# A change to a kernel

A Trainium2 kernel in raw Bass for eight cores. Each change is traced through the code before it is run; then its result is given, and at the end why.

## The inputs

From the reference program:

~~~python
D_MODEL = 1024
BATCH = 4
SEQ = 4096
DEPTH = 1
PLE_DIM = 256
HEAD_DIM = 64
DILATED_CFG = ((128, 1), (512, 4), (2048, 16))
N_GROUPS = 3
HEADS_PER_GROUP = 8
ATT_HEADS = N_GROUPS * HEADS_PER_GROUP
ATT_QKV = ATT_HEADS * HEAD_DIM
ATT_OUT = HEADS_PER_GROUP * HEAD_DIM
ROT_DIM = HEAD_DIM // 4
ROPE_THETA = 500000.0
GLA_HEADS = 4
GLA_DK = 128
GLA_DV = 256
GLA_KEY = GLA_HEADS * GLA_DK
GLA_VAL = GLA_HEADS * GLA_DV
GLA_GATE_RANK = 16
GLA_TAU = 16.0
GLA_CHUNK = 64
EPS = 1e-6
IN_SPLITS = (ATT_QKV, ATT_QKV, ATT_QKV, ATT_OUT,
             GLA_KEY, GLA_KEY, GLA_VAL, GLA_GATE_RANK, GLA_VAL,
             D_MODEL, D_MODEL)
IN_COLS = sum(IN_SPLITS)
def setup_inputs(seed: int = 0) -> dict:
    key = jax.random.key(seed)
    ks = jax.random.split(key, 18)
    f32 = jnp.float32
    def nrm(k, shape, fan_in):
        return jax.random.normal(k, shape, f32) * (fan_in ** -0.5)
    def gain(k, shape):
        return 1.0 + 0.1 * jax.random.normal(k, shape, f32)
    return {
        "x": jax.random.normal(ks[0], (BATCH, SEQ, D_MODEL), f32),
        "p": jax.random.normal(ks[1], (DEPTH, BATCH, SEQ, PLE_DIM), f32),
        "positions": jnp.broadcast_to(jnp.arange(SEQ, dtype=jnp.int32), (BATCH, SEQ)),
        "norm_g": gain(ks[2], (DEPTH, D_MODEL)),
        "w_in": nrm(ks[3], (DEPTH, D_MODEL, IN_COLS), D_MODEL),
        "qk_norm_q": gain(ks[4], (DEPTH, HEAD_DIM)),
        "qk_norm_k": gain(ks[5], (DEPTH, HEAD_DIM)),
        "gla_gate_w2": nrm(ks[6], (DEPTH, GLA_GATE_RANK, GLA_KEY), GLA_GATE_RANK),
        "gla_gate_b": 0.1 * jax.random.normal(ks[7], (DEPTH, GLA_KEY), f32),
        "gla_norm_g": gain(ks[8], (DEPTH, GLA_DV)),
        "w_att_proj": nrm(ks[9], (DEPTH, ATT_OUT, D_MODEL), ATT_OUT),
        "w_gla_proj": nrm(ks[10], (DEPTH, GLA_VAL, D_MODEL), GLA_VAL),
        "w_out": nrm(ks[11], (DEPTH, D_MODEL, D_MODEL), D_MODEL),
        "ple_norm_g": gain(ks[12], (DEPTH, D_MODEL)),
        "w_ple_gate": nrm(ks[13], (DEPTH, D_MODEL, D_MODEL), D_MODEL),
        "w_ple": nrm(ks[14], (DEPTH, PLE_DIM, D_MODEL), PLE_DIM),
    }
~~~

## The kernel

This version passes the check below. Parts that the changes do not touch are left out, as marked.

~~~python
import numpy as np
import ml_dtypes
import concourse.bass as bass
import concourse.mybir as mybir
from concourse.bass_utils import run_bass_kernel_spmd
F32 = mybir.dt.float32
BF16 = mybir.dt.bfloat16
I32 = mybir.dt.int32
AF = mybir.ActivationFunctionType
ALU = mybir.AluOpType
AX = mybir.AxisListType
NPBF = ml_dtypes.bfloat16
# ... lines 13 to 16 left out
C_QA, C_KA, C_VA, C_ZA, C_QG, C_KG, C_VG, C_GLR, C_ZG, C_GA, C_GB = (
# ... lines 18 to 57 left out
        groups.append(lst)
    return groups, NB
GRP, NB = _schedule()
ALLB = [b for g in GRP for b in g]
NTILE = ALLB[-1].qt + 1
OWN_THROUGH = [sum(1 for b in ALLB[:i + 1] if not b.halo) for i in range(NB)]
FREED_BY = {}
for _b in ALLB:
    FREED_BY[_b.kt] = ("k_free", _b.n + 1)
    FREED_BY[_b.vt] = ("v_free", _b.n + 1)
    if not _b.halo:
        FREED_BY[_b.qt] = ("q_free", _b.m + 1)
TILE_DONE = [FREED_BY[_t] for _b in ALLB for _t in ([_b.kt] if _b.halo else [_b.kt, _b.qt])]
GROUP_START = [0, len(GRP[0]), len(GRP[0]) + len(GRP[1]), NB]
def iterations():
    for i in range(NB + 4):
        a = ALLB[i] if i < NB else None
        b = ALLB[i - 2] if 0 <= i - 2 < NB else None
        c = ALLB[i - 3] if 0 <= i - 3 < NB and not ALLB[i - 3].halo else None
        e = ALLB[i - 4] if i - 4 >= GROUP_START[2] and not ALLB[i - 4].halo else None
        yield i, a, b, c, e
def group_columns(g):
    if g < 2:
        gi = GROUPS[g + 1][1]
# ... lines 82 to 88 stand in the diff
X_USES = [sum(1 for p in range(t + 1) if x_slot(p) == x_slot(t)) for t in range(32)]
class Memory:
    def __init__(self, nc):
        self.nc = nc
        self.count = 0
        self.dram(nc)
        self.sbuf()
        self.banks = [nc.alloc_psum_tensor("bank%d" % i, [128, 512], F32).ap() for i in range(8)]
        self.bankb = [b.bitcast(BF16) for b in self.banks]
    def dram(self, nc):
        def din(name, shape, dt):
            return nc.dram_tensor(name, list(shape), dt, kind="ExternalInput").ap()
        self.xs = din("xs", [4096, D], F32)
        self.posb = din("posb", [128, NB], I32)
        self.invf = din("invf", [128, 8], F32)
        self.pT_d = din("pT", [256, T], F32)
        self.cbf_d = din("cbf", [128, 13 * 128], BF16)
        self.trif_d = din("trif", [128, 128], F32)
        self.ng_d = din("ng", [128, D], F32)
        self.png_d = din("png", [128, D], F32)
        self.gq_d = din("gqb", [128, 64], F32)
        self.gk_d = din("gkb", [128, 64], F32)
        self.gqk_d = din("gqk", [128, 2], F32)
        self.gn_d = din("gnb", [128, 256], F32)
# ... lines 113 to 132 left out
    def ring(self, name, n, shape, dt):
        return [self.alloc(name, shape, dt) for _ in range(n)]
    def sbuf(self):
        self.top = 16512
        self.cbf = self.alloc("cbf", [128, 13 * 128], BF16)
        self.ident = self.cbf[:, 0:128]
        self.tri = self.cbf[:, 4 * 128:5 * 128]
        self.mask4 = self.cbf[:, 5 * 128:9 * 128]
        self.mask4h = self.cbf[:, 9 * 128:13 * 128]
        dead = self.top
        self.trif = self.alloc("trif", [128, 128], F32)
        self.gqb = self.alloc("gqb", [128, 64], F32)
        self.gkb = self.alloc("gkb", [128, 64], F32)
        self.gnb = self.alloc("gnb", [128, 256], F32)
# ... lines 147 to 150 left out
        self.gqk = self.alloc("gqk", [128, 2], F32)
# ... lines 152 to 190 left out
    def sbuf_gla(self, tables, base):
        first = self.wbuf[0].rearrange("p c n -> p (c n)")
        second = self.wbuf[1].rearrange("p c n -> p (c n)")
        self.Wkg = second[:, 0:4096].rearrange("p (c n) -> p c n", c=8)
        self.Wqg = second[:, 4096:8192].rearrange("p (c n) -> p c n", c=8)
        self.ktT = [second[:, 8192 + k * 512:8192 + (k + 1) * 512] for k in range(8)]
        self.Wvg = self.uaT.rearrange("p c t -> p (c t)").rearrange("p (c n) -> p c n", c=8)
        self.top = tables
        self.xg = [first[:, k * 1024:(k + 1) * 1024] for k in range(12)] + self.ring("xg", 4, [128, D], BF16)
# ... lines 200 to 204 left out
        self.ek = self.ring("ek", 2, [128, 512], F32)
        self.glr = self.alloc("glr", [128, 512], BF16)
        self.w2s = self.alloc("w2s", [128, 512], BF16)
        self.ktk4 = self.ring("ktk", 2, [128, 4, 4, 128], BF16)
# ... lines 209 to 211 left out
        qt = self.alloc("qtT", [128, 8, 4, 128], BF16)
        self.qtT = [qt[:, k] for k in range(8)]
        self.xn = [qt[:, 2 * k:2 * k + 2].rearrange("p a i t -> p (a i t)") for k in (2, 3)]
# ... lines 215 to 220 left out
        self.dec = self.alloc("dec", [128, 4, 16], F32)
        self.ss1 = self.alloc("ssx", [128, 32], F32)
        self.nr = self.ring("nr", 5, [128, 4], F32)
        self.ss3 = self.alloc("ss", [128, 4], F32)
        self.Sb = [late[:, k] for k in range(2)]
        self.vg = [vg[:, k] for k in range(2)]
        self.ubb = [ubb[:, k] for k in range(2)]
        self.GT = [am[:, k] for k in range(2)]
        self.am = [g.rearrange("p (h t) -> p h t", t=128) for g in self.GT]
        self.ktk = [self.ktk4[k // 4][:, k % 4] for k in range(8)]
        flats = [x.rearrange("p a b -> p (a b)") for x in (late, ubb, vg)] + [self.ktk4[1].rearrange("p i h t -> p (i h t)")]
        self.kd4 = [x.rearrange("p (i f) -> p i f", f=512) for x in flats]
        self.kd = [[k[:, i] for i in range(4)] for k in self.kd4]
        self.xt += [ubst.rearrange("p a c t -> p (a c t)").bitcast(F32), self.U.rearrange("p h e -> p (h e)")]
        self.top = self.xbase + 24576
        self.posi = self.alloc("posi", [128, NB], I32)
        self.posf = self.alloc("posf", [128, NB], F32)
        self.invt = self.alloc("invt", [128, 8], F32)
        self.ang = self.alloc("ang", [128, NB, 8], F32)
        self.angr = self.ring("angr", 2, [128, NB, 8], F32)
        self.kf = self.alloc("kf", [128, NB, 8], F32)
        self.sinT = self.alloc("sinT", [128, NB, 8], F32)
        self.cosT = self.alloc("cosT", [128, NB, 8], F32)
        assert self.top <= self.xbase + 24576 + 16384
# ... lines 245 to 251 stand in the diff
    def sbuf_merge(self, base, limit):
        self.Wzg = self.wbuf[1][:, :, 0:1024]
        self.Wza = self.wbuf[1][:, :, 1024:1536]
        self.ubT = self.hTh.rearrange("p c t -> p (c t)").rearrange("p (j c t) -> p j c t", c=8, t=128)
        self.top = base
        self.wfc = self.ring("wfc", 3, [128, 28, 128], BF16)
        self.sg = self.ring("sg", 2, [128, 512], F32)
        self.y1 = self.ring("yb", 2, [128, 512], F32)
        self.merge_top = self.top
        assert self.top <= limit
        self.top = limit
        self.sz = self.ring("sz", 2, [128, 512], F32)
        self.top = limit
        self.yT = self.alloc("yT", [128, 8, T], BF16)
        self.Wo = self.alloc("Wo", [128, 8, 1024], BF16)
        self.Wpg = self.alloc("Wpg", [128, 8, 1024], BF16)
        self.Wpl = self.alloc("Wpl", [128, 2, 1024], BF16)
        self.pTb.append(self.alloc("pTb", [128, T], BF16))
    def ubtok(self, c, tg):
        return self.ubT[:, 4 * tg:4 * tg + 4, c, :]
    def sbuf_final(self, base, limit):
        first = self.hTo.rearrange("p c t -> p (c t)").bitcast(F32)
        second = self.hTh.rearrange("p c t -> p (c t)").bitcast(F32)
        self.x1 = [(first if J < 8 else second)[:, (J % 8) * 1024:(J % 8 + 1) * 1024] for J in range(NT)]
        third = self.uaT.rearrange("p c t -> p (c t)")
        self.top = base
        fourth = self.alloc("xnT", [128, 8192], BF16)
        self.xnT = [(third if J < 8 else fourth)[:, (J % 8) * 1024:(J % 8 + 1) * 1024].rearrange("p (c t) -> p c t", t=128)
                    for J in range(NT)]
        self.o5 = self.ring("of", 2, [128, D], F32)
        self.xn5 = self.ring("xm", 2, [128, D], BF16)
        assert self.top <= self.merge_top
        self.top = self.merge_top
        self.xt5 = self.ring("xr", 3, [128, D], F32)
        self.pngb = self.alloc("pngb", [128, D], F32)
        self.junk5 = self.alloc("junk", [128, D], BF16)
        self.ss5 = self.alloc("ss", [128, NT], F32)
        self.sg5 = self.xt5[0:2]
        assert self.top <= limit, (self.top, limit)
    def hsrc(self, L0, n, step, c):
# ... lines 292 to 305 stand in the diff
    "xr_in0", "xr_in1", "xr_in2", "o_mm", "x1", "f_sq", "f_root", "f_rec", "xm",
    "xnT_in0", "xnT_in1", "ple_mm", "pg_mm", "sg5", "sg5m", "of", "out_st0", "out_st1",
)
def sp_program(nc, m, s):
    sp_gla(nc, m, s)
    sp_attention(nc, m, s)
    sp_final(nc, m, s)
def sp_gla(nc, m, s):
    sp = nc.sync
    def x_load(t):
        j = X_ORDER[t]
        if X_BEFORE[t] is not None:
            sp.wait_ge(s["xn"], X_BEFORE[t] + 1)
        sp.dma_start(out=m.xt[x_slot(t)], in_=m.xs[j * 128:(j + 1) * 128, :]).then_inc(s["x_in%d" % x_slot(t)], 16)
    def x_columns(t):
        sp.wait_ge(s["xn"], t + 1)
        if t >= 18:
            sp.wait_ge(s["hT_in%d" % (t % 2)], 16 * ((t - 16) // 2))
        sp.dma_start_transpose(out=m.hT_of(t), in_=m.xn_of(t)).then_inc(s["hT_in%d" % (t % 2)], 16)
# ... lines 325 to 338 stand in the diff
        for n in range(32):
            if X_BEFORE[n] == t:
                x_load(n)
    x_load(0)
    sp.dma_start(out=m.ident, in_=m.cbf_d[:, 0:128]).then_inc(s["cbf_in"], 16)
    sp.dma_start(out=m.ngb, in_=m.ng_d).then_inc(s["ngb_in"], 16)
    x_load(1)
    x_load(2)
    for dst, src in ((m.w2rep, m.w2_d), (m.parts, m.parts_d), (m.gbT, m.gb_d)):
        sp.dma_start(out=dst, in_=src).then_inc(s["w2_in"], 16)
    x_load(3)
# ... lines 350 to 362 stand in the diff
    sp.wait_ge(s["q_ps"], 16)
    sp.dma_start(out=m.posi, in_=m.posb).then_inc(s["pos_in"], 16)
    sp.dma_start(out=m.invt, in_=m.invf).then_inc(s["pos_in"], 16)
def sp_attention(nc, m, s):
    sp = nc.sync
    last = GRP[2][0]
    def key_columns(b):
        sp.wait_ge(s["rot"], b.n + 1)
        if b.n >= 5 and OWN_THROUGH[b.n - 4]:
            sp.wait_ge(s["scores"], 2 * OWN_THROUGH[b.n - 4])
        nw = 1 if b.halo else 2
        sp.dma_start_transpose(out=m.kqT[b.n % 5][:, 0:4 * nw, :],
                               in_=m.kqn[b.n % 3][:, 0:nw].rearrange("p w h e -> p (w h e)")).then_inc(
            s["kq_in%d" % (b.n % 3)], 16)
    def out_columns(e):
        sp.wait_ge(s["uab"], 2 * e.J + 2)
        sp.dma_start_transpose(out=m.uaT[:, :, e.J * 128:(e.J + 1) * 128],
                               in_=m.uab[e.J % 2].rearrange("p h e -> p (h e)")).then_inc(s["ua_in%d" % (e.J % 2)], 16)
    def other_groups(J):
        if J == 0:
            for k in range(3):
                sp.wait_ge(s["st_out%d" % k], 16 * len(range(k, 32, 3)))
        if J >= 3:
            sp.wait_ge(s["pv"], 4 * (32 + J - 3) + 4)
# ... lines 387 to 390 left out
        sp.dma_start_transpose(out=m.ubT[:, J], in_=m.scru[J * 128:(J + 1) * 128, :]).then_inc(s["u_in%d" % (J // 4)], 16)
# ... lines 392 to 416 left out
    sp = nc.sync
    sp.wait_ge(s["z_ps"], 48)
    sp.dma_start(out=m.pngb, in_=m.png_d).then_inc(s["png_in"], 16)
    def normed_columns(J):
        sp.wait_ge(s["xm"], J + 1)
        sp.dma_start_transpose(out=m.xnT[J], in_=m.xn5[J % 2]).then_inc(s["xnT_in%d" % (J % 2)], 16)
# ... lines 423 to 425 left out
        sp.dma_start(out=m.xt5[J % 3], in_=m.xs[T + J * 128:T + (J + 1) * 128, :]).then_inc(s["xr_in%d" % (J % 3)], 16)
# ... lines 427 to 436 left out
def hT_wait(eng, s, n):
    eng.wait_ge(s["hT"], min(n, 16))
    if n > 16:
        eng.wait_ge(s["hT_in0"], 16 * ((n - 15) // 2))
        eng.wait_ge(s["hT_in1"], 16 * ((n - 16) // 2))
# ... lines 442 to 450 left out
def pe_attention(nc, m, s):
    pe = nc.tensor
    def scores(b, st):
# ... lines 454 to 463 left out
        pe.matmul(xb, lhsT=m.ident, rhs=msk, start=True, stop=False, skip_group_check=True)
        pe.matmul(yb, lhsT=m.ident, rhs=msk, start=True, stop=False, skip_group_check=True)
# ... lines 466 to 475 left out
    def others(b, st):
# ... lines 477 to 483 left out
        pe.matmul(out, lhsT=m.ident, rhs=m.nat4[J % 3][:, st, :], start=True, stop=False, skip_group_check=True)
        pe.matmul(out, lhsT=m.ident, rhs=m.nat16[J % 3][:, st, :], start=False, stop=False, skip_group_check=True)
# ... lines 486 to 502 left out
    for i, a, b, c, e in iterations():
        if i == 3:
            pe.wait_ge(s["mask_in"], 16)
            pe.wait_ge(s["v_one"], 7)
            pe.wait_ge(s["am"], 16)
        if i in GROUP_START[1:3]:
            pe.wait_ge(s["w2_in%d" % (GROUP_START.index(i) - 1)], 96)
# ... lines 510 to 528 left out
        if NB <= i < NB + 3:
            if i == NB:
                pe.wait_ge(s["w2_in2"], 96)
# ... lines 532 to 536 left out
def unit_tokens(m, u):
    src, b = (m.hTh, 3 - u // 4) if u < 16 else (m.hTo, (u - 16) // 4)
    return [src[:, c, b * 512:(b + 1) * 512] for c in range(8)]
def unit_tile(u):
    return (u // 4) % 2 * 4 + u % 4
def pe_gla(nc, m, s):
    pe = nc.tensor
    pe.wait_ge(s["cbf_in"], 16)
    def x_transposes(t):
        pe.wait_ge(s["xn"], t + 1)
        if t >= 2:
            pe.wait_ge(s["hT"], t - 1)
        pv = m.bankb[6 + t % 2].rearrange("p (c t) -> p c t", t=128)
        for c in range(8):
            x = pe.transpose(out=pv[:, c, :], in_=m.xn_of(t)[:, c * 128:(c + 1) * 128], identity=m.ident)
        x.then_inc(s["x_tr"], 1)
    def gate_rows(g, bank):
        if g == 5:
            pe.wait_ge(s["hT"], 16)
        elif g >= 6:
            pe.wait_ge(s["glrd"], g)
        hT_wait(pe, s, min(4 * g + 4, 32))
        hs = unit_tokens(m, 4 * g)
        for c in range(8):
            mm = pe.matmul(bank, lhsT=m.Wglr[:, c, :], rhs=hs[c], start=(c == 0), stop=(c == 7))
        mm.then_inc(s["glr_ps"], 1)
    def logits(u):
        h = u % 4
        pe.wait_ge(s["glrc"], u // 4 + 1)
        if u >= 1:
            pe.wait_ge(s["ef"], u)
        if u >= 21:
            pe.wait_ge(s["qtT"], u - 16)
        pe.matmul(m.banks[0], lhsT=m.w2s[:, h * 128:(h + 1) * 128], rhs=m.glr, start=True, stop=True).then_inc(
            s["lgt_ps"], 1)
    def k_proj(u):
        h = u % 4
        bank = m.banks[(1, 3)[u % 2] if u < 16 else 1]
        if u >= 17:
# ... lines 576 to 582 stand in the diff
            mm = pe.matmul(bank, lhsT=m.Wkg[:, c, h * 128:(h + 1) * 128], rhs=hs[c], start=(c == 0), stop=(c == 7))
        mm.then_inc(s["k_ps"], 1)
    def q_proj(u):
        h = u % 4
        bank = m.banks[3 if u < 20 else 0]
        if 17 <= u < 20:
            pe.wait_ge(s["qtT"], u - 16)
        if u == 16:
            pe.wait_ge(s["ktT"], 16)
            pe.wait_ge(s["wq_in"], 32)
        if u >= 20:
            pe.wait_ge(s["ef"], u + 1)
        hs = unit_tokens(m, u)
# ... lines 596 to 605 stand in the diff
        for k in range(16):
            it, i = 3 - k // 4, k % 4
            mm = pe.matmul(m.banks[6 + c % 2], lhsT=m.xg[k][:, c * 128:(c + 1) * 128], rhs=m.kd[it][i],
                           start=(k == 0), stop=(k == 15))
        mm.then_inc(s["gt_ps"], 1)
    def halo_state(c):
        pe.wait_ge(s["gt"], c + 1)
        if c == 0:
            pe.wait_ge(s["wv_in"], 64)
            pe.wait_ge(s["glrd"], 5)
        for h in range(4):
            mm = pe.matmul(m.banks[4 + h // 2][:, (h % 2) * 256:(h % 2 + 1) * 256], lhsT=m.GT[c % 2][:, h * 128:(h + 1) * 128],
                           rhs=m.Wvg[:, c, h * 256:(h + 1) * 256], start=(c == 0 and h % 2 == 0), stop=(c == 7),
                           skip_group_check=True)
        mm.then_inc(s["s_ps"], 1)
    def values(j):
        for half in range(2):
            if j == 0:
                pe.wait_ge(s["u0"] if half else s["qtT"], 2 if half else 4)
                pe.wait_ge(s["sb0"], 2)
            else:
                pe.wait_ge(s["U"], 4 * (j - 1) + 2 * half + 2)
            for c in range(8):
                mm = pe.matmul(m.banks[3 + half], lhsT=m.hTo[:, c, j * 128:(j + 1) * 128],
                               rhs=m.Wvg[:, c, half * 512:(half + 1) * 512], start=(c == 0), stop=(c == 7))
            mm.then_inc(s["v_ps"], 1)
    def inner(j):
        n, i = j // 4, j % 4
        pe.wait_ge(s["qtT"], 4 * n + 4)
        pe.wait_ge(s["ktT"], 16 + 4 * n + 4)
        if j == 0:
            pe.wait_ge(s["sb0"], 2)
        else:
            pe.wait_ge(s["am"], j)
        for h in range(4):
            u = 16 + 4 * n + h
            mm = pe.matmul(m.banks[5][:, h * 128:(h + 1) * 128], lhsT=m.ktT[unit_tile(u)][:, i * 128:(i + 1) * 128],
                           rhs=m.qtT[unit_tile(u)][:, i, :], start=True, stop=True)
        mm.then_inc(s["att_ps"], 1)
    def state_sum(j):
# ... lines 646 to 652 stand in the diff
                h = 2 * hp + hh
                mm = pe.matmul(m.banks[3 + hp][:, hh * 256:(hh + 1) * 256], lhsT=m.ktk[4 * (n % 2) + i][:, h, :],
                               rhs=m.vg[j % 2][:, h * 256:(h + 1) * 256], start=True, stop=True)
            mm.then_inc(s["kv_ps"], 1)
    def outputs(j):
        n, i = j // 4, j % 4
        pe.wait_ge(s["am"], j + 1)
        pe.wait_ge(s["vg"], 2 * j + 2)
        for hp in range(2):
            if j == 0:
                pe.wait_ge(s["gt"], 8)
            else:
                pe.wait_ge(s["ubb"], 4 * (j - 1) + 2 * hp + 2)
            for hh in range(2):
                h = 2 * hp + hh
                u = 16 + 4 * n + h
                reg = m.banks[6 + hp][:, hh * 256:(hh + 1) * 256]
                if j >= 1:
                    pe.wait_ge(s["Sb"], 4 * (j - 1) + h + 1)
                pe.matmul(reg, lhsT=m.qtT[unit_tile(u)][:, i, :], rhs=m.Sb[(j + 1) % 2][:, h * 256:(h + 1) * 256],
                          start=True, stop=False)
                mm = pe.matmul(reg, lhsT=m.am[j % 2][:, h, :], rhs=m.vg[j % 2][:, h * 256:(h + 1) * 256],
                               start=False, stop=True)
            mm.then_inc(s["o_ps"], 1)
    for t in X_STEPS[0]:
        x_transposes(t)
    pe.wait_ge(s["wglr"], 1)
    gate_rows(0, m.banks[4])
    k_proj(0)
    pe.wait_ge(s["w2part"], 7)
    logits(0)
    for u in range(16):
        if u >= 1:
            k_proj(u)
        logits(u + 1)
        if u % 4 == 2:
# ... lines 689 to 694 stand in the diff
    for x in range(4):
        u = 16 + x
        if x >= 1:
# ... lines 698 to 703 stand in the diff
            k_proj(u)
            halo_state(2 * x - 1)
        halo_rows(2 * x + 1)
        if x >= 1:
            q_proj(u)
        halo_state(2 * x)
    halo_state(7)
    gate_rows(5, m.banks[2])
    for j in range(16):
        u = 20 + j
        values(j)
        inner(j)
        if j < 12:
            logits(u)
            k_proj(u)
        if j == 12:
            pe.wait_ge(s["w1_in"], 96)
            pe.wait_ge(s["qtT"], 16)
            pe.wait_ge(s["ef"], 32)
            attn_project(nc, m, s, ALLB[0], ALLB[0].kt, 512, "k_mm")
        if j == 14:
            pe.wait_ge(s["ktT"], 32)
            attn_project(nc, m, s, ALLB[0], ALLB[0].vt, 1024, "v_mm")
# ... lines 727 to 830 left out
def act_turns(nc, m, s, lo, hi):
# ... lines 832 to 839 left out
    for i, a, b, c, e in iterations():
        if not lo <= i < hi:
            continue
        if i == 0:
            act.wait_ge(s["kv_ps"], 30)
            act.wait_ge(s["qtT"], 16)
# ... lines 846 to 865 left out
            if a.n >= 7 and OWN_THROUGH[a.n - 6]:
                act.wait_ge(s["pv"], 4 * OWN_THROUGH[a.n - 6])
            act.activation(out=m.V[a.n % 7][:, :, 0:64], in_=m.banks[a.vt % 4].rearrange("p (h e) -> p h e", e=64),
                           func=AF.Copy).then_inc(s["v_free"], 1)
        if c is not None and c.d != 1:
            act.wait_ge(s["pv"], 4 * c.m + 4)
            if c.m >= 3:
                act.wait_ge(s["st_out%d" % (c.m % 3)], 16 * (c.m // 3))
            act.activation(out=m.ost[c.m % 3][:, 1, :], in_=m.banks[7][:, 0:260], func=AF.Copy).then_inc(s["pvB_out"], 1)
        if a is not None and not a.halo:
            act.wait_ge(s["q_mm"], a.m + 1)
            act.wait_ge(s["ssq"], a.n + a.m)
            act.activation(out=m.sqs[(a.n + a.m + 1) % 2], in_=m.banks[a.qt % 4], func=AF.Square, scale=0.125).then_inc(
                s["sqq"], 1)
def act_exp(nc, m, s, c, st):
    act = nc.scalar
    act.wait_ge(s["scores"], 2 * c.m + st + 1)
    for which in range(2):
        e = 4 * c.m + 2 * st + which
        if e >= 4:
            act.wait_ge(s["pv"], e - 3)
        act.activation(out=m.PT[e % 4], in_=m.banks[4 + which], func=AF.Exp, scale=0.125).then_inc(s["ex"], 1)
def act_gla(nc, m, s):
    act = nc.scalar
# ... lines 890 to 898 stand in the diff
        act.activation(out=col, in_=col, func=AF.Ln, scale=1.0 / D, bias=EPS).then_inc(s["x_ln"], 1)
        act.wait_ge(s["x_ln"], t + 1)
        act.activation(out=col, in_=col, func=AF.Exp, scale=-0.5).then_inc(s["x_rs"], 1)
    def sines():
        for k, dst in enumerate((m.sinT, m.cosT)):
            act.wait_ge(s["angle"], k + 1)
            act.activation(out=dst, in_=m.angr[k], func=AF.Sin).then_inc(s["table"], 1)
    def gate_rows(g, bank):
        act.wait_ge(s["glr_ps"], g + 1)
        act.wait_ge(s["lgt_ps"], 4 * g)
        act.activation(out=m.glr, in_=bank, func=AF.Copy).then_inc(s["glr"], 1)
    def gate(u):
        ef = m.ef[u % 2]
        act.wait_ge(s["lgt_ps"], u + 1)
        if u >= 2:
            act.wait_ge(s["ek"], u - 1)
        if u >= 18:
            act.wait_ge(s["qtT"], u - 17)
            act.wait_ge(s["dec"], u - 17)
        if u == 0:
            act.wait_ge(s["negb"], 1)
        act.activation(out=ef, in_=m.banks[0], func=AF.Exp, scale=-1.0, bias=m.negb[:, u % 4:u % 4 + 1]).then_inc(s["ef"], 1)
        act.wait_ge(s["ef"], u + 1)
        act.activation(out=ef, in_=ef, func=AF.Ln, bias=1.0).then_inc(s["sp"], 1)
    def decays(u):
        ef, h = m.ef[u % 2], u % 4
        act.wait_ge(s["cum"], u + 1)
        if u >= 2:
            act.wait_ge(s["ktT"], u - 1)
        if u < 16:
            act.wait_ge(s["nr"], u + 1)
            act.activation(out=m.ek[u % 2], in_=ef, func=AF.Exp, scale=1.0 / 16, bias=m.nr[u // 4 + 1][:, h:h + 1]).then_inc(
                s["ek"], 1)
            return
        act.activation(out=m.ek[u % 2], in_=ef, func=AF.Exp, scale=1.0 / 16).then_inc(s["ek"], 1)
        act.wait_ge(s["ek"], u + 1)
        n = (u - 16) // 4
        act.activation(out=m.dec[:, h, 4 * n:4 * n + 4], in_=ef[:, 127:512:128], func=AF.Exp, scale=-1.0 / 16).then_inc(
            s["dec"], 1)
        act.wait_ge(s["dec"], u - 15)
        act.activation(out=ef, in_=ef, func=AF.Exp, scale=-1.0 / 16).then_inc(s["eq"], 1)
    def halo_rows(c):
        act.wait_ge(s["gt_ps"], c + 1)
        if c >= 2:
            act.wait_ge(s["s_ps"], c - 1)
        act.activation(out=m.GT[c % 2], in_=m.banks[6 + c % 2], func=AF.Copy).then_inc(s["gt"], 1)
# ... lines 945 to 973 left out
    for u in range(16):
# ... lines 975 to 978 left out
        for t in X_STEPS[2 + u]:
            stats(t)
    for x in range(4):
# ... lines 982 to 987 left out
        for t in X_STEPS[18 + x]:
            stats(t)
    for half in range(2):
        act.wait_ge(s["s_ps"], 8)
        act.wait_ge(s["u0"], half + 1)
        act.activation(out=m.Sb[1][:, half * 512:(half + 1) * 512], in_=m.banks[4 + half], func=AF.Copy).then_inc(s["sb0"], 1)
    gate_rows(5, m.banks[2])
    for j in range(16):
# ... lines 996 to 1002 left out
        for t in X_STEPS[22 + j]:
# ... lines 1004 to 1057 left out
def dve_positions(nc, m, s):
    v = nc.vector
    v.wait_ge(s["pos_in"], 32)
# ... lines 1061 to 1082 left out
def dve_tables(nc, m, s):
    v = nc.vector
    v.tensor_tensor(out=m.gprod, in0=m.gqk[:, 0:1], in1=m.gqk[:, 1:2], op=ALU.mult).then_inc(s["gprod"], 1)
    v.wait_ge(s["table"], 2)
    for w, gain in enumerate((m.gkb, m.gqb)):
# ... lines 1088 to 1097 left out
def dve_turns(nc, m, s, lo, hi):
# ... lines 1099 to 1148 left out
    for i, a, b, c, e in iterations():
        if not lo <= i < hi:
            continue
        if i == 0:
# ... lines 1153 to 1155 left out
            v.wait_ge(s["eq"], 16)
# ... lines 1157 to 1184 left out
def dve_gla(nc, m, s):
    v = nc.vector
    v.memset(m.rmask, 1.0).then_inc(s["g_zero"], 1)
    v.memset(m.nr[0], 0.0).then_inc(s["g_zero"], 1)
    v.wait_ge(s["g_zero"], 2)
    v.memset(m.rmask[:, 0:512:128], 0.0).then_inc(s["g_zero"], 1)
    def weight_parts():
        high = m.ek[0].bitcast(BF16)[:, 0:512]
        mid = m.ek[1].bitcast(BF16)[:, 0:512]
        v.wait_ge(s["w2_in"], 48)
# ... lines 1195 to 1218 left out
        v.wait_ge(s["glrb"], g + 1)
        v.tensor_tensor(out=m.glr[96:128, :], in0=rest[96:128, :], in1=m.glr[96:128, :], op=ALU.subtract).then_inc(
            s["glrc"], 1)
    def normalise(t):
        v.wait_ge(s["x_rs"], t + 1)
        v.scalar_tensor_tensor(out=m.xn_of(t), in0=m.xt[x_slot(t)], scalar=m.ss1[:, t:t + 1], in1=m.ngb, op0=ALU.mult,
                               op1=ALU.mult).then_inc(s["xn"], 1)
    def rows(t):
        v.wait_ge(s["x_tr"], t + 1)
        v.tensor_copy(out=m.hT_of(t), in_=m.bankb[6 + t % 2].rearrange("p (c t) -> p c t", t=128)).then_inc(s["hT"], 1)
    def sums(u):
        ef, h = m.ef[u % 2], u % 4
        v.wait_ge(s["sp"], u + 1)
        if u < 16:
            v.tensor_tensor_scan(out=ef, data0=ef, data1=ef, initial=0.0, op0=ALU.add, op1=ALU.max).then_inc(s["cum"], 1)
            v.wait_ge(s["cum"], u + 1)
            if u >= 4:
                v.wait_ge(s["nr"], u - 3)
            v.scalar_tensor_tensor(out=m.nr[u // 4 + 1][:, h:h + 1], in0=ef[:, 511:512], scalar=-1.0 / 16,
                                   in1=m.nr[u // 4][:, h:h + 1], op0=ALU.mult, op1=ALU.add).then_inc(s["nr"], 1)
        else:
            v.tensor_tensor_scan(out=ef, data0=m.rmask, data1=ef, initial=0.0, op0=ALU.mult, op1=ALU.add).then_inc(s["cum"], 1)
    def keys(u):
# ... lines 1242 to 1249 stand in the diff
    def queries(u):
        bank = m.banks[3 if u < 20 else 0]
        v.wait_ge(s["q_ps"], u - 15)
        v.wait_ge(s["eq"], u - 15)
# ... lines 1254 to 1264 stand in the diff
            v.wait_ge(s["o_ps"], 2 * (j - 1))
        v.tensor_tensor(out=m.am[j % 2], in0=m.banks[5].rearrange("p (h t) -> p h t", t=128),
                        in1=m.trif.unsqueeze(1).to_broadcast([128, 4, 128]), op=ALU.mult).then_inc(s["am"], 1)
    def states(j):
        for h in range(4):
            if h % 2 == 0:
                v.wait_ge(s["kv_ps"], 2 * j + h // 2 + 1)
            kv = m.banks[3 + h // 2][:, (h % 2) * 256:(h % 2 + 1) * 256]
            if j == 0:
                v.wait_ge(s["u0"], 2)
                v.tensor_tensor(out=m.U[:, h, :], in0=m.U[:, h, :], in1=kv, op=ALU.add).then_inc(s["U"], 1)
            else:
                v.wait_ge(s["U"], 4 * (j - 1) + h + 1)
                if j <= 15:
                    v.wait_ge(s["Sb"], 4 * (j - 1) + h + 1)
                v.scalar_tensor_tensor(out=m.U[:, h, :], in0=m.U[:, h, :], scalar=m.dec[:, h, j - 1:j], in1=kv,
                                       op0=ALU.mult, op1=ALU.add).then_inc(s["U"], 1)
    def out_norm(j):
        v.wait_ge(s["ors"], j + 1)
        if j >= 2:
            v.wait_ge(s["u_st%d" % (j % 2)], 16 * (j // 2))
        for h in range(4):
            v.scalar_tensor_tensor(out=m.ubb[j % 2][:, h * 256:(h + 1) * 256],
                                   in0=m.banks[6 + h // 2][:, (h % 2) * 256:(h % 2 + 1) * 256],
                                   scalar=m.ss3[:, h:h + 1], in1=m.gnb, op0=ALU.mult, op1=ALU.mult).then_inc(s["ubb"], 1)
    v.wait_ge(s["ngb_in"], 16)
    normalise(0)
    normalise(1)
    rows(0)
    normalise(2)
    rows(1)
    v.wait_ge(s["wgl_in"], 16)
    v.tensor_copy(out=m.Wglr.rearrange("p c (r n) -> p c r n", n=16),
                  in_=m.Wgl.unsqueeze(2).to_broadcast([128, 8, 8, 16])).then_inc(s["wglr"], 1)
    normalise(3)
    rows(2)
    rows(3)
    weight_parts()
    v.wait_ge(s["g_zero"], 3)
    gate_parts(0, m.banks[4])
    sums(0)
    normalise(4)
    normalise(5)
    for u in range(16):
        keys(u)
# ... lines 1310 to 1315 stand in the diff
        for t in X_STEPS[2 + u]:
            normalise(t)
    for x in range(4):
        u = 16 + x
        if x >= 1:
# ... lines 1321 to 1326 stand in the diff
        for t in X_STEPS[18 + x]:
            normalise(t)
    for half in range(2):
        v.wait_ge(s["s_ps"], 8)
        v.tensor_copy(out=m.U[:, 2 * half:2 * half + 2, :], in_=m.banks[4 + half].rearrange("p (h e) -> p h e", e=256)).then_inc(
            s["u0"], 1)
    v.wait_ge(s["const_b"], 80)
    for j in range(16):
        u = 20 + j
        if j >= 1:
            out_norm(j - 1)
        band(j)
        if j < 12 and j % 4 == 0:
            gate_parts(5 + j // 4, m.banks[2])
        if j < 12:
            sums(u)
            keys(u)
        if j < 15:
            states(j)
        if j < 12:
            queries(u)
        for t in X_STEPS[22 + j]:
            normalise(t)
        if j == 15:
# ... lines 1351 to 1359 left out
def dve_z(nc, m, s):
# ... lines 1361 to 1363 left out
    for k, (tg, which, fc) in enumerate(Z_TILES):
# ... lines 1365 to 1367 left out
        if which == "g":
            dst = m.ubtok(fc, tg)
            v.tensor_tensor(out=dst, in0=dst, in1=m.sz[k % 2].rearrange("p (k t) -> p k t", t=128), op=ALU.mult).then_inc(
                s["z_out"], 1)
        else:
            dst = m.uaT[:, fc, tg * 512:(tg + 1) * 512]
            v.tensor_tensor(out=dst, in0=dst, in1=m.sz[k % 2], op=ALU.mult).then_inc(s["z_out"], 1)
# ... lines 1375 to 1411 left out
                            op=ALU.add).then_inc(s["x1"], 1)
        if J >= 1:
            normed(J - 1)
    v.wait_ge(s["x1"], 32)
    normed(15)
    for J in range(NT):
        for half in range(2):
            hc = slice(half * 512, (half + 1) * 512)
            sg = m.sg5[J % 2][:, hc]
            v.wait_ge(s["sg5"], 2 * J + half + 1)
            v.wait_ge(s["ple_mm"], 2 * J + half + 1)
            v.tensor_tensor(out=sg, in0=m.banks[4 * (1 - J % 2) + half], in1=sg, op=ALU.mult).then_inc(s["sg5m"], 1)
            v.wait_ge(s["sg5m"], 2 * J + half + 1)
            if J >= 2:
                v.wait_ge(s["out_st%d" % (J % 2)], 16 * (J // 2))
            v.tensor_tensor(out=m.o5[J % 2][:, hc], in0=sg, in1=m.x1[J][:, hc], op=ALU.add).then_inc(s["of"], 1)
def pool_program(nc, m, s):
    pool_gla(nc, m, s)
    pool_attention(nc, m, s)
    pool_merge(nc, m, s)
    pool_out(nc, m, s)
def columns(m, c0, c1, col, width):
    return m.w_in[c0 * 128:c1 * 128, col:col + width].rearrange("(c p) n -> p c n", p=128)
def pool_gla(nc, m, s):
# ... lines 1436 to 1444 stand in the diff
    for k in range(4):
        pool.wait_ge(s["k_ps"], 2 * k + 5)
        c, col = 4 * (k % 2), 512 * (k // 2)
        pool.dma_start(out=m.Wvg[:, c:c + 4, col:col + 512], in_=columns(m, c, c + 4, C_VG + col, 512)).then_inc(s["wv_in"], 16)
    def out_store(j):
        pool.wait_ge(s["ubb"], 4 * j + 4)
        pool.dma_start(out=m.scru[j * 128:(j + 1) * 128, :], in_=m.ubb[j % 2]).then_inc(s["u_st%d" % (j % 2)], 16)
    def states(j):
        for h in range(4):
            pool.wait_ge(s["U"], 4 * j + h + 1)
            pool.wait_ge(s["dec"], 4 * (j // 4) + h + 1)
            if j >= 1:
                pool.wait_ge(s["o_ps"], 2 * (j - 1) + h // 2 + 1)
            pool.tensor_scalar(out=m.Sb[j % 2][:, h * 256:(h + 1) * 256], in0=m.U[:, h, :], scalar1=m.dec[:, h, j:j + 1],
                               scalar2=None, op0=ALU.mult).then_inc(s["Sb"], 1)
    pool.wait_ge(s["gt_ps"], 8)
    for j in range(16):
        if j < 6:
            pool.wait_ge(s["v_ps"], 2 * j + 2)
            o, col = ((512, C_KA + 1024), (1024, C_VA + 1024), (0, C_QA + 1024))[j // 2]
            c = 4 * (j % 2)
            pool.dma_start(out=m.wbuf[0][:, c:c + 4, o:o + 512], in_=columns(m, c, c + 4, col, 512)).then_inc(s["w1_in"], 16)
        if j >= 1:
            out_store(j - 1)
# ... lines 1469 to 1473 left out
def pool_attention(nc, m, s):
# ... lines 1475 to 1477 left out
    for g in range(3):
# ... lines 1479 to 1482 left out
        for p in range(6):
# ... lines 1484 to 1486 left out
            pool.dma_start(out=m.wbuf[(g + 1) % 2][:, c:c + 4, o:o + 512], in_=columns(m, c, c + 4, col, 512)).then_inc(
                s["w2_in%d" % g], 16)
def pool_merge(nc, m, s):
# ... lines 1490 to 1497 left out
    for fc in range(8):
        if fc >= 3:
            pool.wait_ge(s["y_ps"], 8 * (fc - 2))
        for (nch, off), src in zip(FC_PART, srcs):
            pool.dma_start(out=m.wfc[fc % 3][:, off:off + nch, :],
                           in_=src[:, fc * 128:(fc + 1) * 128].rearrange("(c p) n -> p c n", p=128)).then_inc(
# ... lines 1504 to 1509 left out
        if fc >= 2:
            for dst, src in bigs[2 * fc - 4:2 * fc - 2]:
                pool.dma_start(out=dst, in_=src.rearrange("(c p) n -> p c n", p=128)).then_inc(s["big_in"], 16)
# ... lines 1513 to 1536 left out
def _host_consts(hf):
    p = np.arange(128)
    kp, qp = p[:, None], p[None, :]
    ident = np.eye(128, dtype=np.float32)
# ... lines 1541 to 1544 left out
    cbf = np.concatenate([ident, m_prev, m_cur, m_halo, tri, m_prev, m_cur, m_prev, m_cur,
                          m_halo, m_cur, m_halo, m_cur], axis=1).astype(NPBF)
    return cbf, tri
# ... lines 1548 to 1550 left out
def _prep_inputs(x, p, positions, norm_g, w_in, qk_norm_q, qk_norm_k, gla_gate_w2, gla_gate_b,
# ... lines 1552 to 1561 left out
    shared = {
# ... lines 1563 to 1565 left out
        "gqb": np.ascontiguousarray(np.broadcast_to(qk_norm_q[0][None, :], (128, 64))),
        "gkb": np.ascontiguousarray(np.broadcast_to(qk_norm_k[0][None, :], (128, 64))),
        "gqk": np.ascontiguousarray(np.stack([_other_gain(qk_norm_q[0]), _other_gain(qk_norm_k[0])], axis=1)),
        "gnb": np.ascontiguousarray(np.broadcast_to(gla_norm_g[0][None, :], (128, 256))),
# ... lines 1570 to 1575 left out
    for core in range(8):
        b, hf = core // 2, core % 2
        cbf, tri = _host_consts(hf)
# ... lines 1579 to 1592 left out
        m.update({"xs": xs, "posb": posb, "pT": np.ascontiguousarray(p[0, b, hf * T:(hf + 1) * T, :].T),
                  "cbf": cbf, "trif": tri})
# ... lines 1595 to 1607 left out
~~~

## The check

Each version is built for the chip and then run in the instruction-level simulator with its race detector on. The run must end, and the outputs must be finite and agree with the reference within bounds. A version can fail by a data race, a semaphore race, a deadlock, NaN or inf, wrong values, a read of memory that it has not written, or a refusal by the build. The simulator fills memory that was never written with NaN and refuses most reads of bytes that still belong to an earlier tile.

## Change 1, to the kernel above

~~~diff
--- before.py
+++ after.py
@@ -82,7 +82,7 @@
         return ((0, C_QA + gi * 512), (512, C_KA + gi * 512), (1024, C_VA + gi * 512))
     return ((0, C_ZG), (512, C_ZG + 512), (1024, C_ZA))
 X_ORDER = [j for b in (3, 2, 1, 0) for j in range(4 * b, 4 * b + 4)] + list(range(16, 32))
-X_STEPS = [[0, 1, 2, 3], [4, 5], [6, 7]] + [[t] for t in range(8, 32)] + [[] for _ in range(12)]
+X_STEPS = [[0, 1, 2, 3], [4, 5], [6, 7]] + [[t] for t in range(8, 20)] + [[], []] + [[t] for t in range(20, 32)] + [[] for _ in range(10)]
 def x_slot(t):
     return t % 4 if t < 27 else t % 3
 X_BEFORE = [max([p for p in range(t) if x_slot(p) == x_slot(t)], default=None) for t in range(32)]
@@ -245,7 +245,7 @@
     def xn_of(self, t):
         if t < 16:
             return self.xg[X_ORDER[t]]
-        return self.xn[t % 2] if t < 26 else self.xg[12 + t % 4]
+        return self.xn[t % 2] if t < 24 else self.xg[12 + t % 4]
     def hT_of(self, t):
         j = X_ORDER[t]
         return (self.hTh if j < 16 else self.hTo)[:, :, (j % 16) * 128:(j % 16 + 1) * 128]
@@ -292,14 +292,14 @@
         src, s = (self.hTh, L0) if L0 < T else (self.hTo, L0 - T)
         return src[:, c, s:s + (n - 1) * step + 1:step]
 SIGNALS = (
-    "cbf_in", "mask_in", "ngb_in", "w2_in", "const_b", "pos_in", "x_in0", "x_in1", "x_in2", "x_in3", "wgl_in", "wk_in0", "wk_in1", "wk_in2", "wk_in3", "wq_in", "wv_in", "w1_in", "w2_in0", "w2_in1", "w2_in2",
+    "cbf_in", "mask_in", "ngb_in", "w2_in", "const_b", "pos_in", "x_in0", "x_in1", "x_in2", "x_in3", "wgl_in", "wk_in0", "wk_in1", "wq_in", "wv_in", "w1_in", "w2_in0", "w2_in1", "w2_in2",
     "x_sq", "x_ln", "x_rs", "xn", "x_tr", "hT", "hT_in0", "hT_in1",
     "posf", "ang", "angstep", "angle", "table",
     "v_one", "k_mm", "v_mm", "q_mm", "k_free", "v_free", "q_free", "sqk", "sqq", "ssq", "lnv", "rs", "rt1", "rt2",
     "gtab", "rot", "kq_in0", "kq_in1", "kq_in2", "qT", "scores", "ex", "pv", "pvA_out", "pvB_out", "rl", "uab", "ua_in0", "ua_in1", "gprod",
     "st_out0", "st_out1", "st_out2", "nat_in0", "nat_in1", "nat_in2",
     "u_st0", "u_st1", "u_in0", "u_in1", "u_in2", "u_in3", "g_zero", "w2part", "negb", "wglr", "glr_ps", "glr", "glrd", "glrb", "glrc", "lgt_ps", "ef",
-    "sp", "cum", "nr", "ek", "eq", "dec", "k_ps", "q_ps", "ktT", "qtT", "kd_in0", "kd_in1", "kd_in2", "kd_in3", "gt_ps", "gt", "s_ps", "u0", "sb0",
+    "sp", "cum", "nr", "ek", "eq", "dec", "k_ps", "q_ps", "ktT", "qtT", "kt_ps", "ktk", "kd_in0", "kd_in1", "kd_in2", "kd_in3", "gt_ps", "gt", "s_ps", "u0", "sb0",
     "U", "Sb", "v_ps", "vg", "att_ps", "am", "kv_ps", "o_ps", "osq", "oln", "ors", "ubb",
     "z_ps", "sz", "z_out",
     "m_in0", "m_in1", "m_in2", "big_in", "png_in", "y_ps", "sg", "y1", "y2", "yT",
@@ -325,14 +325,13 @@
     def key_rows(u):
         h = u % 4
         sp.wait_ge(s["ktT"], u + 1)
-        if u >= 4:
-            sp.wait_ge(s["kd_in%d" % h], 16 * (u // 4))
+        if u >= 20:
+            sp.wait_ge(s["kd_in%d" % h], 16 * ((u - 16) // 4))
         if u == 20:
             sp.wait_ge(s["gt_ps"], 8)
         if u >= 24:
             sp.wait_ge(s["kv_ps"], 8 * ((u - 24) // 4) + 8)
-        dst = m.kd4[u // 4][:, :, h * 128:(h + 1) * 128] if u < 16 else m.ktk4[(u // 4) % 2][:, :, h, :]
-        sp.dma_start_transpose(out=dst, in_=m.ktT[unit_tile(u)]).then_inc(s["kd_in%d" % h], 16)
+        sp.dma_start_transpose(out=m.ktk4[(u // 4) % 2][:, :, h, :], in_=m.ktT[unit_tile(u)]).then_inc(s["kd_in%d" % h], 16)
     def x_next(t):
         if t >= 16:
             x_columns(t)
@@ -350,13 +349,15 @@
     sp.wait_ge(s["wk_in0"], 16)
     for t in range(4):
         x_next(t)
-    for dst, src in ((m.trif, m.trif_d), (m.gqb, m.gq_d), (m.gkb, m.gk_d), (m.gqk, m.gqk_d), (m.gnb, m.gn_d)):
-        sp.dma_start(out=dst, in_=src).then_inc(s["const_b"], 16)
-    sp.dma_start(out=m.cbf[:, 128:13 * 128], in_=m.cbf_d[:, 128:13 * 128]).then_inc(s["mask_in"], 16)
     for t in X_STEPS[1]:
         x_next(t)
     for u in range(32):
-        key_rows(u)
+        if u == 16:
+            for dst, src in ((m.trif, m.trif_d), (m.gqb, m.gq_d), (m.gkb, m.gk_d), (m.gqk, m.gqk_d), (m.gnb, m.gn_d)):
+                sp.dma_start(out=dst, in_=src).then_inc(s["const_b"], 16)
+            sp.dma_start(out=m.cbf[:, 128:13 * 128], in_=m.cbf_d[:, 128:13 * 128]).then_inc(s["mask_in"], 16)
+        if u >= 16:
+            key_rows(u)
         for t in X_STEPS[2 + u]:
             x_next(t)
     sp.wait_ge(s["k_ps"], 32)
@@ -576,7 +577,7 @@
             pe.wait_ge(s["ktT"], u)
         elif u >= 2:
             pe.wait_ge(s["ktT"], u - 1)
-        if u < 4:
+        if u < 2:
             pe.wait_ge(s["wk_in%d" % u], 16)
         hs = unit_tokens(m, u)
         for c in range(8):
@@ -596,10 +597,18 @@
         for c in range(8):
             mm = pe.matmul(bank, lhsT=m.Wqg[:, c, h * 128:(h + 1) * 128], rhs=hs[c], start=(c == 0), stop=(c == 7))
         mm.then_inc(s["q_ps"], 1)
+    def k_transposes(u):
+        tv = m.bankb[(2, 5)[u % 2]][:, 0:512].rearrange("p (i t) -> p i t", t=128)
+        pe.wait_ge(s["ktT"], u + 1)
+        if u >= 2:
+            pe.wait_ge(s["ktk"], u - 1)
+        src = m.ktT[unit_tile(u)]
+        for i in range(4):
+            t = pe.transpose(out=tv[:, i, :], in_=src[:, i * 128:(i + 1) * 128], identity=m.ident)
+        t.then_inc(s["kt_ps"], 1)
     def halo_rows(c):
         if c == 0:
-            for h in range(4):
-                pe.wait_ge(s["kd_in%d" % h], 64)
+            pe.wait_ge(s["ktk"], 16)
             pe.wait_ge(s["hT"], 16)
         if c >= 2:
             pe.wait_ge(s["gt"], c - 1)
@@ -646,7 +655,7 @@
         n, i = j // 4, j % 4
         if i == 0:
             for h in range(4):
-                pe.wait_ge(s["kd_in%d" % h], 16 * (n + 5))
+                pe.wait_ge(s["kd_in%d" % h], 16 * (n + 1))
         for hp in range(2):
             pe.wait_ge(s["vg"], 2 * j + hp + 1)
             for hh in range(2):
@@ -689,6 +698,8 @@
             if u >= 6:
                 pe.wait_ge(s["glrd"], u // 4 + 1)
             gate_rows(u // 4 + 1, m.banks[4])
+        if u >= 1:
+            k_transposes(u - 1)
         for t in X_STEPS[1 + u]:
             if t < 16:
                 x_transposes(t)
@@ -698,6 +709,7 @@
             logits(u)
         if x == 0:
             k_proj(u)
+            k_transposes(15)
             q_proj(u)
         halo_rows(2 * x)
         if x >= 1:
@@ -890,9 +902,9 @@
     def stats(t):
         col = m.ss1[:, t:t + 1]
         act.wait_ge(s["x_in%d" % x_slot(t)], 16 * X_USES[t])
-        if 18 <= t < 26:
+        if 18 <= t < 24:
             act.wait_ge(s["hT_in%d" % (t % 2)], 16 * ((t - 16) // 2))
-        if t >= 30:
+        if t >= 28:
             act.wait_ge(s["hT_in%d" % (t % 2)], 16 * ((t - 18) // 2))
         act.activation(out=m.xn_of(t), in_=m.xt[x_slot(t)], func=AF.Square, accum_out=col).then_inc(s["x_sq"], 1)
         act.wait_ge(s["x_sq"], t + 1)
@@ -1242,8 +1254,10 @@
         bank = m.banks[(1, 3)[u % 2] if u < 16 else 1]
         v.wait_ge(s["k_ps"], u + 1)
         v.wait_ge(s["ek"], u + 1)
-        if u >= 8:
-            v.wait_ge(s["kd_in%d" % (u % 4)], 16 * ((u - 8) // 4 + 1))
+        if 8 <= u < 24:
+            v.wait_ge(s["kt_ps"], u - 7)
+        if u >= 24:
+            v.wait_ge(s["kd_in%d" % (u % 4)], 16 * ((u - 24) // 4 + 1))
         if u >= 24:
             v.wait_ge(s["att_ps"], 4 * ((u - 24) // 4) + 4)
         v.tensor_tensor(out=m.ktT[unit_tile(u)], in0=bank, in1=m.ek[u % 2], op=ALU.mult).then_inc(s["ktT"], 1)
@@ -1254,11 +1268,16 @@
         if u >= 24:
             v.wait_ge(s["o_ps"], 2 * (4 * ((u - 24) // 4) + 4))
         if u == 20:
-            v.wait_ge(s["hT_in0"], 80)
-            v.wait_ge(s["hT_in1"], 80)
+            v.wait_ge(s["hT_in0"], 64)
+            v.wait_ge(s["hT_in1"], 64)
         v.scalar_tensor_tensor(out=m.qtT[unit_tile(u)], in0=bank.rearrange("p (i t) -> p i t", t=128), scalar=128.0 ** -0.5,
                                in1=m.ef[u % 2].rearrange("p (i t) -> p i t", t=128), op0=ALU.mult, op1=ALU.mult).then_inc(
             s["qtT"], 1)
+    def key_rows(u):
+        h = u % 4
+        tv = m.bankb[(2, 5)[u % 2]][:, 0:512].rearrange("p (i t) -> p i t", t=128)
+        v.wait_ge(s["kt_ps"], u + 1)
+        v.tensor_copy(out=m.kd4[u // 4][:, :, h * 128:(h + 1) * 128], in_=tv).then_inc(s["ktk"], 1)
     def band(j):
         v.wait_ge(s["att_ps"], j + 1)
         if j >= 2:
@@ -1310,6 +1329,8 @@
         sums(u + 1)
         if u % 4 == 2:
             gate_parts(u // 4 + 1, m.banks[4])
+        if u >= 1:
+            key_rows(u - 1)
         for t in X_STEPS[1 + u]:
             if t < 16:
                 rows(t)
@@ -1321,6 +1342,7 @@
             sums(u)
         if x == 0:
             keys(u)
+            key_rows(15)
         if x >= 1:
             keys(u)
         queries(u)
@@ -1436,9 +1458,8 @@
     pool = nc.gpsimd
     pool.dma_start(out=m.Wgl, in_=columns(m, 0, 8, C_GLR, 16)).then_inc(s["wgl_in"], 16)
     pool.wait_ge(s["x_in1"], 16)
-    for h in range(4):
-        pool.dma_start(out=m.Wkg[:, :, h * 128:(h + 1) * 128], in_=columns(m, 0, 8, C_KG + h * 128, 128)).then_inc(
-            s["wk_in%d" % h], 16)
+    pool.dma_start(out=m.Wkg[:, :, 0:128], in_=columns(m, 0, 8, C_KG, 128)).then_inc(s["wk_in0"], 16)
+    pool.dma_start(out=m.Wkg[:, :, 128:512], in_=columns(m, 0, 8, C_KG + 128, 384)).then_inc(s["wk_in1"], 16)
     for k in range(2):
         pool.wait_ge(s["k_ps"], 2 * k + 1)
         pool.dma_start(out=m.Wqg[:, 4 * k:4 * k + 4, :], in_=columns(m, 4 * k, 4 * k + 4, C_QG, 512)).then_inc(s["wq_in"], 16)
~~~

### Trace

1. Hunks, in order.
 - `X_STEPS`: two empty steps after t=19, two fewer empties at the tail.
 - `xn_of`: tiles 24 and 25 move from `xn` to `xg[12+t%4]`.
 - `SIGNALS`: `wk_in2`, `wk_in3` go; `kt_ps`, `ktk` arrive.
 - SP `key_rows`: only units 16..31, `kd_in` counts rebased.
 - SP prologue: `const_b` and `mask_in` DMAs move to u=16.
 - PE: `k_proj` waits for `wk_in` only when u<2; new `k_transposes` into banks 2 and 5; `halo_rows` waits for `ktk`; `state_sum` count becomes n+1; two call sites.
 - ACT `stats`: bounds 24 and 28.
 - DVE: `keys` waits, `queries` constant 64, new `key_rows` copying PSUM to `kd4`, two call sites.
 - Pool: `Wkg` in two DMAs instead of four.

2. Step list. Old length: 3+24+12 = 39. New: 3+12+2+12+10 = 39. t=8..19 keep index t-5 (3..14), indices 15 and 16 are empty, and t=20..31 take index t-3 (17..28). With `X_STEPS[2+u]`, t=19 is at u=12 and t=20 at u=15. With `18+x`, t=21..24 fall on x=0..3. With `22+j`, t=25..31 fall on j=0..6. Every tile from 0 to 31 occurs once.

3. Can tile 24 overwrite `xg[12]` while `halo_rows` still reads it? Tile 24 is at index 21, x=3, exactly where tile 26 stood before. The writer is ACT `stats(24)`; ACT's `halo_rows(c)` waits `gt_ps >= c+1`, but its placement within x=3 is in left-out lines. The first user of these buffers keeps its place, so the printed boundary moves consistently. Tiles 25..27 come at j=0..2, later still.

4. Reuse in `xg[12..15]`. Tile 28 reuses tile 24's buffer. The wait is `hT_in0 >= 16*((28-18)//2)` = 80; even columns 16, 18, 20, 22, 24 make five DMAs, 80. Tile 29 needs five odd ones (17..25): (11)//2 = 5. Tile 31: 13//2 = 6, odd 17..27. All agree. Can the counts be met by a mixture of DMAs? `x_columns(t)` for t>=18 first waits for the previous DMA of the same parity, so one per semaphore is in flight.

5. `xn` sits in `qt[4..7]`. `queries(20)` writes `qtT[4]`, since unit_tile(20) = 4. The last tiles in `xn` are now 22 and 23. Even 16, 18, 20, 22 is four, 64; odd 17..23 is four, 64. The new constant 64 is exact, and units 21..23 follow on the same in-order engine.

6. `Wkg`. First DMA covers columns 0:128, `wk_in0`; second 128:512, width 384, `wk_in1`. `k_proj(0)` waits the first, `k_proj(1)` the second, and units 2 and 3 come later on PE. Pool issues the cast, as the Trainium skill's DMA page requires for a cast during DMA. SP's `wk_in0 >= 16` still has its producer.

7. New PE transposes: `bankb[(2,5)[u%2]][:, 0:512]` gives 1 KiB of one bank. Four 128x128 bf16 transposes go in, each a contiguous 256-byte run. The Trainium skill's PSUM page says transposes write the input dtype and place elements correctly in even aligned runs. `ktT` comes from `wbuf`, bf16, and `ident` is the same operand `x_transposes` uses.
 Each block turns [dk, token] into [token, dk]; the copy puts block i at `kd4[u//4][:, i, h*128:...]`, shape [128,4,128] both sides, which is what `kd[it][i]` reads.

8. Who else uses banks 2 and 5 then? Through u=15: `logits` bank 0, `k_proj` 1 and 3, `gate_rows` 4, `x_transposes` 6 and 7. `halo_state` writes banks 4 and 5, but `halo_rows(0)` first waits `ktk >= 16`, so DVE has finished reading both banks. `gate_rows(5, m.banks[2])` comes after that. Between transposes, u=2 waits `ktk >= 1` (unit 0, bank 2); u=15 waits `ktk >= 14` (unit 13, bank 5). No PE write can meet a DVE read.

9. `ktT` reuse. `keys(8)` overwrites tile 0 after `kt_ps >= 1`; `keys(16)` after 9 (unit 8); `keys(23)` after 16 (unit 15). `keys(24)` takes tile 0 from unit 16 and waits `kd_in0 >= 16`, the first DMA now on it; `keys(28)` waits 32. `att_ps` still covers `inner`. The count 16 for `kt_ps` is reached by `k_transposes(15)`.

10. `kd_in` rebased. `key_rows(20)` waits 16 for unit 16, unit 28 waits 48. `state_sum` n=0 waits 16, n=3 waits 64, the four DMAs of units 16, 20, 24, 28. Unit 20 writes `ktk4[1]`, aliased by `kd4[3]`, after `gt_ps >= 8`. The other `kd4` aliases (`late`, `ubb`, `vg`) are read by the same matmuls, and their later printed writers follow `s_ps` or `gt_ps`.

11. Can the new waits form a cycle? Trip u=1: DVE does `keys(1)`, `sums(2)`, then `key_rows(0)` waits `kt_ps >= 1`. PE does `k_proj(1)`, `logits(2)`, then `k_transposes(0)` on `ktT >= 1`, set by `keys(0)`. Trip u=14: PE `gate_rows(4)` asks hT_in 32 each, tiles 16..19, the last normalised by DVE at u=12; then `k_transposes(13)` asks `ktT` 14 and `ktk` 12, both from DVE trips up to 13. DVE's `gate_parts(4)` precedes `key_rows(13)`, and PE's order matches.
 x=0: `k_proj(16)` lets `keys(16)` run, then `k_transposes(15)` needs `ktT` 16 (from u=15) and releases `key_rows(15)`; `q_proj(16)` follows and `queries(16)` after it. No cycle.

12. Later tiles arrive two steps later. `gate_rows(5)` needs t=23, normalised at x=2, SP u=18 after `key_rows(18)`, which needs `keys(18)` of the same x. This precedes PE's point after x=3. For g=6, t=27 is ready at j=2, and g=7 needs t=31 at j=6. The PE call for g=6 and 7 is in left-out lines; DVE consumes those rows first at j=4 and j=8. A call in j=3 and j=7 is safe; one early in j=2 would hang, but no printed line shows it.

13. Moved constants. `trif` is first read in `band(0)`, behind `const_b >= 80`; the mask is behind `mask_in >= 16` at i=3. `ident` has its own earlier DMA. SP reaches u=16 after `x_next(20)`, which needs only DVE u=15. `U` as `xt[3]` serves t=23 at x=2, and DVE overwrites it only after the x loop. Posi DMAs wait `q_ps >= 16`, beyond t=31.

14. Forecast: every printed count and bank closes. The riskiest new access is `k_transposes(15)` into bank 5 just ahead of `halo_state(0)`; `pe.wait_ge(s["ktk"], 16)` closes it. The remaining risk is the hidden placement of PE's `gate_rows(6)` against the delayed tiles, and any hidden `kd_in` count. A pass is expected.

Verdict before the run: it passes the check (chance of passing: 85 in 100).

### Result

The version passed the check. It also gave the right result on a Trainium2 chip.

## Why change 1 passed

A near version deadlocked:

~~~text
DeadlockException: Deadlock detected!
simulate(): machine quiescent with 5 timeline(s) still parked — deadlock:
  Core 0: SP waits for DVE, DVE waits for SP.
  Core 0: SP is stuck at I-272 (EventSemaphore, just before kernel.py:324): s_xn (Sem122) is 25 and must be >= 26. DVE I-12381 (TensorScalarPtr, kernel.py:1236) would add 1, but comes 3 instructions after I-12378, where DVE is stuck; 6 more instructions would add to it.
[cut]
~~~

From that version to this one:

~~~diff
--- before.py
+++ after.py
@@ -246,5 +246,5 @@
         if t < 16:
             return self.xg[X_ORDER[t]]
-        return self.xn[t % 2] if t < 26 else self.xg[12 + t % 4]
+        return self.xn[t % 2] if t < 24 else self.xg[12 + t % 4]
     def hT_of(self, t):
         j = X_ORDER[t]
@@ -903,7 +903,7 @@
         col = m.ss1[:, t:t + 1]
         act.wait_ge(s["x_in%d" % x_slot(t)], 16 * X_USES[t])
-        if 18 <= t < 26:
+        if 18 <= t < 24:
             act.wait_ge(s["hT_in%d" % (t % 2)], 16 * ((t - 16) // 2))
-        if t >= 30:
+        if t >= 28:
             act.wait_ge(s["hT_in%d" % (t % 2)], 16 * ((t - 18) // 2))
         act.activation(out=m.xn_of(t), in_=m.xt[x_slot(t)], func=AF.Square, accum_out=col).then_inc(s["x_sq"], 1)
@@ -1269,6 +1269,6 @@
             v.wait_ge(s["o_ps"], 2 * (4 * ((u - 24) // 4) + 4))
         if u == 20:
-            v.wait_ge(s["hT_in0"], 80)
-            v.wait_ge(s["hT_in1"], 80)
+            v.wait_ge(s["hT_in0"], 64)
+            v.wait_ge(s["hT_in1"], 64)
         v.scalar_tensor_tensor(out=m.qtT[unit_tile(u)], in0=bank.rearrange("p (i t) -> p i t", t=128), scalar=128.0 ** -0.5,
                                in1=m.ef[u % 2].rearrange("p (i t) -> p i t", t=128), op0=ALU.mult, op1=ALU.mult).then_inc(
~~~

The place most easily broken is the meeting of tiles 24 and 25 with `queries(20)`. `xn` lies in `qt` slots 4 to 7, and `queries(20)` writes slot 4; in this kernel DVE first waits there until every tile staged in `xn` has been transposed out.

The new `X_STEPS` puts tile 25 at index 22. On DVE, trip j=0 therefore runs `queries(20)` and only afterwards `normalise(25)`.

In the near version `xn_of` still used `t < 26`, so `queries(20)` waited for 80 on `hT_in1`: tiles 17, 19, 21, 23 and 25. SP's `x_columns(25)` waits `s["xn"], t + 1`, that is 26, and the message shows 25. DVE is stuck at I-12378. The `hT_in1` wait is likely that instruction: the `qtT` write, the `x_rs` wait and the `xn` write follow it, which makes I-12381 the third. Six more increments are tiles 26 to 31.

Here `t < 24` sends tiles 24 and 25 to `xg[12]` and `xg[13]`. The waits need only 64, four tiles of each parity up to 22 and 23, normalised at x=1 and x=2, ahead of `queries(20)`. The `t >= 28` wait in `stats` guards the reused `xg` buffers. The rule, from the code and the message: an in-order engine may not wait for work that depends on its own later instruction.

The trace in hindsight. Step 5 decided it: the last `xn` tiles are 22 and 23, and 64 is four transposes on each parity. It checked the count, though it did not set that wait against `normalise(25)` later in the same DVE trip; step 11's cycle search also left this pair out. Step 14 ranked bank 5 as the riskiest access, while the near run broke at the `xn` wait.

Steps 3 and 12 rested on left-out lines, as they say, and step 13's `U` as `xt[3]` on the unprinted start of `xt`. The pass settles, for this program, step 12's doubt about a hang from `gate_rows(6)` and step 14's about hidden `kd_in` counts; the reported chip result is right as well.

To carry over. When a change delays steps of a software pipeline on an in-order engine, check each wait that counts those steps' results against where that same engine now issues the instruction they depend on, as well as the count itself.
